# A change to a kernel

A Trainium2 kernel in Tile for eight cores. Each change is traced through the code before it is run; then its result is given, and at the end why.

## The inputs

From the reference program:

~~~python
D_MODEL = 1024
BATCH = 1
SEQ = 128
DEPTH = 1
DEC_BATCH = 1
DEC_SEQ = 1024
PAST_LEN = 128
GRID_W = 64
EPS = 1e-6
D_SSD = 2 * D_MODEL
SSD_HEADDIM = 64
SSD_HEADS = D_SSD // SSD_HEADDIM
SSD_STATE = 128
SSD_GROUPS = 4
SSD_CONV = 3
SSD_CHUNK = 128
BC_W = SSD_GROUPS * SSD_STATE
CONV_CH = D_SSD + 2 * BC_W
D_SGU = D_MODEL
SGU_CHUNK = 128
SGU_GROUP_DIM = 128
SGU_GROUPS = D_SGU // SGU_GROUP_DIM
D_FF = 2816
FFN_CONV = 3
SPLIT_Z = D_SSD
SPLIT_XBC = SPLIT_Z + CONV_CH
SPLIT_DT = SPLIT_XBC + 2 * SSD_HEADS
SPLIT_U = SPLIT_DT + D_SGU
SPLIT_V = SPLIT_U + D_SGU
SPLIT_GA = SPLIT_V + D_MODEL
IN_COLS = SPLIT_GA + D_MODEL
kernel_name = "hybrid_ssd_sgu_convffn_flow_step"
_first_inputs = setup_float32
_narrow_inputs = setup_float32
~~~

The reference program's inputs, by name, type and shape, before any split over the cores:

~~~text
x_prompt: bfloat16 [1, 128, 1024]
x_sample: bfloat16 [1, 1024, 1024]
state_ssd_fwd: bfloat16 [1, 1, 32, 64, 128]
state_ssd_bwd: bfloat16 [1, 1, 32, 64, 128]
c: bfloat16 [1, 1024]
c_ctx: bfloat16 [1024]
w_mod: bfloat16 [1, 1024, 6144]
b_mod: bfloat16 [1, 6144]
norm_mix_pre: bfloat16 [1, 1024]
norm_mix_post: bfloat16 [1, 1024]
norm_ffn_pre: bfloat16 [1, 1024]
norm_ffn_post: bfloat16 [1, 1024]
w_in: bfloat16 [1, 1024, 9280]
ssd_conv_w: bfloat16 [1, 3, 3072]
ssd_conv_b: bfloat16 [1, 3072]
ssd_a_log: bfloat16 [1, 2, 32]
ssd_dt_bias: bfloat16 [1, 2, 32]
ssd_d: bfloat16 [1, 32]
ssd_norm: bfloat16 [1, 2048]
sgu_norm_w: bfloat16 [1, 1024]
sgu_norm_b: bfloat16 [1, 1024]
sgu_w: bfloat16 [1, 8, 128, 128]
sgu_b: bfloat16 [1, 8, 128]
w_branch_ssd: bfloat16 [1, 2048, 1024]
w_branch_sgu: bfloat16 [1, 1024, 1024]
w_out: bfloat16 [1, 1024, 1024]
ffn_w_up: bfloat16 [1, 1024, 5632]
ffn_conv_w: bfloat16 [1, 3, 3, 5632]
ffn_conv_b: bfloat16 [1, 5632]
ffn_w_down: bfloat16 [1, 2816, 1024]
~~~

## The kernel

This version passes the check below. Parts that the changes do not touch are left out, as marked.

~~~python
import ml_dtypes
import numpy as np
import concourse.bass as bass
from concourse import mybir
F32 = mybir.dt.float32
BF = mybir.dt.bfloat16
AF = mybir.ActivationFunctionType
ALU = mybir.AluOpType
GROUPS = [list(range(8))]
ALL8 = ("core_a", "core_b", "hbm")
EPS = 1e-6
NSLOT = 3
def input_shard_spec():
    return {
        "x_prompt": (None, ALL8, None),
        "x_sample": (None, ALL8, None),
        "state_ssd_fwd": (None, None, ALL8, None, None),
        "state_ssd_bwd": (None, None, ALL8, None, None),
        "w_mod": (None, None, ALL8),
        "b_mod": (None, ALL8),
        "ssd_a_log": (None, None, ALL8),
        "ssd_dt_bias": (None, None, ALL8),
        "ssd_d": (None, ALL8),
    }
def _consts():
    k = np.arange(128)[:, None]
    i = np.arange(128)[None, :]
    ident = (k == i)
    tf = (k <= i)
    tb = (k >= i)
# ... lines 31 to 44 stand in the diff
        tc.tile_pool(name="wk", bufs=2) as wk,
        tc.tile_pool(name="wp", bufs=NSLOT) as wp,
        tc.tile_pool(name="psp", bufs=8, space=bass.MemoryType.PSUM) as psp,
    ):
        def P32(name):
            return psp.tile([128, 512], F32, name=name, tag="ps")
        def P16(name):
# ... lines 52 to 129 stand in the diff
        sy.dma_start(out=sgwp[:], in_=ins["sgu_w"][0, :, bass.ds(pid * 16, 16), :].rearrange("g i j -> i g j"))
        sgb = C([1, 8, 144], BF, "sgb")
        sy.dma_start(out=sgb[0:1, :, 0:128], in_=ins["sgu_b"][0:1, :, :])
        sy.dma_start(out=sgb[0:1, :, 128:144], in_=ins["sgu_b"][0:1, :, bass.ds(pid * 16, 16)])
        lnw = C([128, 1024], BF, "lnw", tag="o1")
        lnb = C([128, 1024], BF, "lnb", tag="o2")
        sy.dma_start(out=lnw[:], in_=ins["sgu_norm_w"][0, :].partition_broadcast(128))
        sy.dma_start(out=lnb[:], in_=ins["sgu_norm_b"][0, :].partition_broadcast(128))
# ... lines 138 to 146 stand in the diff
            return w
        w_in2 = w_in[0, :, :]
        wV = [whalf(w_in2, 8, V0 + 512 * i, "wV%d" % i) for i in range(2)]
# ... lines 150 to 174 stand in the diff
            xpv = xps[:, 0:576].rearrange("p (k c) -> p k c", k=4)
            for kk in range(4):
                k = 4 * hf + kk
# ... lines 178 to 199 stand in the diff
                incs = [cc.remote_dma_broadcast_einops(d, a, remote_sem=cc.sems[i], repeat="R p f -> S p R f") for i, (d, a) in enumerate(zip(dst, src))]
                for i, d in enumerate(dst):
                    cc.wait_inc(cc.sems[i], incs[i], acquire=[d])
        def alltoall(dst, src):
            with tc.collective(replica_groups=GROUPS, shared_outs=[dst], sems=1) as cc:
                inc = cc.remote_dma_broadcast_einops(dst, src, remote_sem=cc.sems[0], rearrange="R p S f -> S p R f")
                cc.wait_inc(cc.sems[0], inc, acquire=[dst])
        allgather([mall[:]], [mown[:].rearrange("p j c -> p (j c)")])
# ... lines 208 to 222 stand in the diff
            ks = slice(4 * hf, 4 * hf + 4)
            for c, cs, n in ((1, slice(0, 128), 128), (0, slice(128, 144), 16)):
                v.tensor_tensor(xn[:, ks, cs], xn[:, ks, cs], bc(g1[:, c, ks], n), ALU.mult)
                v.tensor_tensor(hown[:, ks, cs], xn[:, ks, cs], bc(modv(0, c)[:, ks], n), ALU.add)
        allgather([h[:].rearrange("p r k c -> p r (k c)") for h in hall],
                  [hown[:, 4 * i:4 * i + 4, :].rearrange("p k c -> p (k c)") for i in range(2)])
        def expand(m, name, gv=None):
            o = C([128, 8, 144], BF, name)
            for c, cs, n in ((1, slice(0, 128), 128), (0, slice(128, 144), 16)):
                src = gv[:, c, :] if gv is not None else modv(m, c)
                g.tensor_copy(o[:, :, cs], bc(src, n))
            return o
        hp = C([128, 8, 128], BF, "hp")
        for i in range(2):
            v.tensor_copy(hp[:, 4 * i:4 * i + 4, :].rearrange("p k (r c) -> p k r c", c=16), hall[i][:, :, :, 128:144].rearrange("p r k c -> p k r c"))
        def hcols(hset, k, q):
            hx = hset[k // 4]
            if q < 2:
                return hx[:, 4 * q:4 * q + 4, k % 4, 0:128]
            return hx[:, :, k % 4, 128:144]
# ... lines 243 to 245 left out
        QN = (512, 512, 128)
        def pview(ap, q):
            return ap[:, 0:QN[q]].rearrange("p (a b) -> p a b", b=(128 if q < 2 else 16))
        rps = P32("rps")
        t.matmul(rps[:, 0:16], lhsT=ones[0:1, :], rhs=srow[:], start=True, stop=True)
# ... lines 251 to 253 left out
        s.activation(Aneg[:], brow[:, 8:16], AF.Exp)
        v.tensor_scalar(Aneg[:], Aneg[:], -1.0, None, ALU.mult)
        dps = P32("dps")
        for c in range(9):
            for k in range(8):
                t.matmul(dps[:, 8 * c:8 * c + 8], lhsT=hchunk(hall, k, c), rhs=wssd[:, k, 768:776], start=(k == 0), stop=(k == 7))
        dtr = C([128, 2, 9, 4], F32, "dtr")
        for d in range(2):
            v.tensor_tensor(dtr[:, d], dps[:, 0:72].rearrange("p (c d h) -> p d c h", c=9, d=2)[:, d], bc(brow[:, 4 * d:4 * d + 4], 9, 1), ALU.add)
        dab = C([128, 72], F32, "dab")
        dtf = dtr[:].rearrange("p d c h -> p (d c h)")
        v.scalar_tensor_tensor(dab[:], dtf, -1.0, dtf, ALU.mult, ALU.max)
        s.activation(dab[:], dab[:], AF.Exp, scale=-1.0)
        s.activation(dab[:], dab[:], AF.Ln, bias=1.0)
        dt = C([128, 2, 9, 4], F32, "dt")
        v.scalar_tensor_tensor(dt[:].rearrange("p d c h -> p (d c h)"), dtf, 0.0, dab[:], ALU.max, ALU.add)
        a = C([128, 2, 9, 4], F32, "a")
        for d in range(2):
            v.tensor_tensor(a[:, d], dt[:, d], bc(Aneg[:, 4 * d:4 * d + 4], 9, 1), ALU.mult)
        aps = P32("aps")
        a2 = a[:].rearrange("p d c h -> p d (c h)")
        t.matmul(aps[:, 0:36], lhsT=Tf32, rhs=a2[:, 0, :], start=True, stop=True)
        t.matmul(aps[:, 36:72], lhsT=Tb32, rhs=a2[:, 1, :], start=True, stop=True)
        t.matmul(aps[:, 72:144], lhsT=ones32, rhs=a[:].rearrange("p d c h -> p (d c h)"), start=True, stop=True)
        acs = C([128, 72], F32, "acs")
        v.tensor_copy(acs[:], aps[:, 0:72])
        wdec = C([128, 2, 9, 4], F32, "wdec")
        wdf = wdec[:].rearrange("p d c h -> p (d c h)")
        v.tensor_tensor(wdf, aps[:, 72:144], acs[:], ALU.subtract)
        s.activation(wdf, wdf, AF.Exp)
# ... lines 284 to 300 stand in the diff
        def evac(o, i):
            ev[0] += 1
            if ev[0] % 2:
# ... lines 304 to 333 stand in the diff
                t.transpose(tp[:, 128 * j:128 * j + 128], xbc[:, j, cs], ident)
            evac(xB[:, c, :], tp[:, 0:384])
            xw = wk.tile([128, 2, 4, 64], BF, name="xw")
            x4 = xB[:, c, 0:256].rearrange("p (h e) -> p h e", h=4)
            v.tensor_tensor(xw[:], bc(x4, 2, 1), bc(wdec[:, :, c, :], 64, 3), ALU.mult)
            sp = P32("sp")
            if c < 8:
                t.matmul(sp[:], lhsT=xB[:, c, 256:384], rhs=xw[:].rearrange("p d h e -> p (d h e)"), start=True, stop=True)
                s.copy(Sall[:, c].rearrange("p d e -> p (d e)"), sp[:])
            else:
                for d in range(2):
                    for tl in range(2):
# ... lines 346 to 365 stand in the diff
            cs = slice(128 * c, 128 * c + 128)
            R = wk.tile([128, 2, 4, 128], BF, name="R")
            for d, T, eng in ((0, Tf, v), (1, Tb, g)):
                eng.tensor_tensor(R[:, d], bc(T, 4, 1), bc(a[:, d, c, :], 128, 2), ALU.mult)
            cbp = P32("cbp")
            t.matmul(cbp[:, 0:128], lhsT=xbc[:, 2, cs], rhs=xbc[:, 3, cs], start=True, stop=True)
            CB = wk.tile([128, 2, 128], BF, name="CB")
            v.tensor_tensor(CB[:], bc(cbp[:, 0:128], 2, 1), TfTb.rearrange("p (d i) -> p d i", d=2), ALU.mult)
            Dp = P32("Dp")
            Rf = R[:].rearrange("p d h i -> p d (h i)")
# ... lines 376 to 382 stand in the diff
            x4 = xB[:, c, 0:256].rearrange("p (h e) -> p h e", h=4)
            g.tensor_tensor(xd[:], bc(x4, 2, 1), bc(dt[:, :, c, :], 64, 3), ALU.mult)
            if c < 8:
                CE = wk.tile([128, 2, 4, 128], BF, name="CE")
# ... lines 387 to 393 stand in the diff
            nmm = 4 if c < 8 else 2
            for tl in range(2):
                for i in range(nmm):
                    for hh in range(2):
                        h = 2 * tl + hh
                        o = ypv[64 * hh:64 * hh + 64, tl, :]
                        d = i % 2
                        if i < 2:
                            l, r = xd[:, d, h, :], M[:, d, h, :]
                        else:
                            l, r = H[:, c, d, 64 * h:64 * h + 64], CE[:, d, h, :]
                        t.matmul(o, lhsT=l, rhs=r, start=(i == 0), stop=(i == nmm - 1))
            y1 = wk.tile([128, 2, 128], BF, name="y1")
            for tl in range(2):
                v.scalar_tensor_tensor(y1[:, tl, :], xbc[:, tl, cs], Dcol[:, tl:tl + 1], ypv[:, tl, :], ALU.mult, ALU.add)
            if c < 8:
                v.tensor_tensor(ysend[:, c, :, 0:128], y1[:], zs[:, :, cs], ALU.mult)
            else:
                v.tensor_tensor(ysend[:, :, :, 128:144].rearrange("p s t i -> p t s i"), y1[:].rearrange("p t (s i) -> p t s i", s=8),
                                zs[:, :, cs].rearrange("p t (s i) -> p t s i", s=8), ALU.mult)
        alltoall(yall.rearrange("p r t i -> p r (t i)"), ysend.rearrange("p r t i -> p r (t i)"))
        hst2 = C([128, 2, 8, 256], BF, "hst2", tag="A1")
        hstall = [hst2[:, d] for d in range(2)]
        allgather(hstall, [hst[:, d].rearrange("p t n -> p (t n)") for d in range(2)])
        for d in range(2):
# ... lines 419 to 427 stand in the diff
        gw2e = expand(5, "gw2e", gw2)
        sgT = C([128, 8, 144], BF, "sgT")
        for hf in range(2):
            tp = P16("sgp")
            tv = tp[:, 0:576].rearrange("p (k c) -> p k c", k=4)
            for kk in range(4):
                gg = 4 * hf + kk
                t.transpose(tv[:, kk, 0:128], sgw[:, gg, :], ident)
                t.transpose(tv[:, kk, 128:144], sgwp[:, gg, :], ident[0:16, 0:16])
            v.tensor_copy(sgT[:, 4 * hf:4 * hf + 4, :], tv)
        def ln_v(lhs, name):
            vps = [P32("vps%d" % i) for i in range(2)]
            st6 = C([128, 2, 6], F32, name + "st")
# ... lines 441 to 447 left out
            v.tensor_scalar(rv[:], mv[:, 1:2], EPS, None, ALU.add)
            g.tensor_tensor(rv[:], rv[:], half[:, 0:1], ALU.pow)
            vn = C([128, 1024], BF, name, tag=name)
            for i in range(2):
                v.tensor_scalar(vn[:, 512 * i:512 * i + 512], vps[i][:], mv[:, 0:1], rv[:], ALU.subtract, ALU.mult)
            v.tensor_tensor(vn[:], vn[:], lnw[:], ALU.mult)
            v.tensor_tensor(vn[:], vn[:], lnb[:], ALU.add)
# ... lines 455 to 457 left out
        def tok_proj(w, fn):
            for j0 in range(0, 8, 3):
                n = min(3, 8 - j0)
                ps = P32("tk")
                pv = ps[:, 0:144 * n].rearrange("p (j c) -> p j c", c=144)
                for j in range(n):
                    for k in range(8):
                        t.matmul(pv[:, j, :], lhsT=w[(j0 + j) // 4][:, k, 128 * ((j0 + j) % 4):128 * ((j0 + j) % 4) + 128], rhs=hown[:, k, :], start=(k == 0), stop=(k == 7))
                fn(j0, n, pv)
        uT = C([128, 8, 144], BF, "uT", tag="t1")
        tok_proj(wU, lambda j0, n, pv: v.tensor_copy(uT[:, j0:j0 + n, :], pv))
        ysg = C([128, 8, 144], BF, "ysg", tag="t3")
        for j0 in range(0, 8, 3):
            n = min(3, 8 - j0)
            ps = P32("sps")
            pv = ps[:, 0:144 * n].rearrange("p (j c) -> p j c", c=144)
            for j in range(n):
                gg = j0 + j
                t.matmul(pv[:, j, :], lhsT=ones[0:1, :], rhs=sgb[0:1, gg, :], start=True, stop=False)
                t.matmul(pv[:, j, 0:128], lhsT=vns[:, 128 * gg:128 * gg + 128], rhs=sgT[:, gg, 0:128], start=False, stop=False)
                t.matmul(pv[:, j, 128:144], lhsT=vnp[:, 128 * gg:128 * gg + 128], rhs=sgT[:, gg, 128:144], start=False, stop=True)
# ... lines 479 to 486 stand in the diff
        fup = ins["ffn_w_up"]
        for hf in range(2):
            sy.dma_start(out=wup[:, :, 352 * hf:352 * hf + 352], in_=fup[0, :, bass.ds(pid * 352 + 2816 * hf, 352)].rearrange("(k p) n -> p k n", p=128))
        m2 = C([128, 8, 144], BF, "m2", tag="t2")
        for j0 in range(0, 8, 3):
            n = min(3, 8 - j0)
            ps = P32("bgp")
            pv = ps[:, 0:144 * n].rearrange("p (j c) -> p j c", c=144)
# ... lines 495 to 509 stand in the diff
            ps = P32("bsp")
            pv = ps[:, 0:144 * n].rearrange("p (j c) -> p j c", c=144)
            for j in range(n):
                for k in range(16):
                    t.matmul(pv[:, j, :], lhsT=wSS[(j0 + j) // 2][:, k, 128 * ((j0 + j) % 2):128 * ((j0 + j) % 2) + 128], rhs=yw[:, k, :], start=(k == 0), stop=(k == 15))
            v.tensor_tensor(m1[:, j0:j0 + n, :], pv, ga[:, j0:j0 + n, :], ALU.mult)
            v.tensor_tensor(m1[:, j0:j0 + n, :], m1[:, j0:j0 + n, :], m2[:, j0:j0 + n, :], ALU.add)
        mix = C([128, 8, 144], BF, "mix", tag="t1")
        sq1 = C([128, 8, 144], BF, "sq1", tag="sq")
        for j0 in range(0, 8, 3):
            n = min(3, 8 - j0)
            ps = P32("mxp")
            pv = ps[:, 0:144 * n].rearrange("p (j c) -> p j c", c=144)
            for j in range(n):
                for k in range(8):
# ... lines 525 to 544 stand in the diff
        for q in range(3):
            n = 128 if q < 2 else 96
            for r0 in range(0, 8, 4):
                w = wslot("wd%d%d" % (q, r0))[:].rearrange("p (r n) -> p r n", r=4)
                for r1 in range(0, 4, 2):
# ... lines 550 to 565 stand in the diff
        for q in (2,):
            g.memset(gs[q][96:128, :, :], 0.0)
        def grid(u_):
            return u_[:, 0:1188].rearrange("p (r c) -> p r c", c=66)
        for tl in range(3):
            n = 128 if tl < 2 else 96
# ... lines 572 to 578 stand in the diff
                    for k in range(8):
                        t.matmul(pview(ps[0:n, :], q), lhsT=wup[:, k, c0:c0 + n], rhs=hcols(h2all, k, q), start=(k == 0), stop=(k == 7))
                    if q < 2:
# ... lines 582 to 597 stand in the diff
                        s.activation(gel[0:n, cs], ps[0:n, 0:QN[q]], AF.Gelu_apprx_tanh, bias=bcol)
                    else:
                        o = gs[tl][0:n, 4 * q:4 * q + 4, 0:128] if q < 2 else gs[tl][0:n, :, 128:144]
                        v.scalar_tensor_tensor(o, pview(ps[0:n, :], q), bcol, pview(gel[0:n, OFF[q]:OFF[q] + 512], q) if q < 2 else gel[0:n, 1024:1152].rearrange("p (a b) -> p a b", b=16), ALU.add, ALU.mult)
            alltoall(gall[tl], gs[tl][:])
        fps = [P32("fps%d" % i) for i in range(3)]
        for q in range(3):
# ... lines 605 to 607 left out
                    o = fps[j // 3][:, 144 * (j % 3):144 * (j % 3) + 144]
                    t.matmul(o, lhsT=wd[2 * q + r // 4][0:n, r % 4, 128 * j:128 * j + 128], rhs=gall[q][0:n, r, :],
                             start=(q == 0 and r == 0 and j % 3 == 0), stop=(q == 2 and r == 7), skip_group_check=True)
        sq3 = C([128, 8, 144], BF, "sq3", tag="sq")
        ff = C([128, 8, 144], BF, "ff", tag="t3")
        for b in range(3):
            n = min(3, 8 - 3 * b)
# ... lines 615 to 622 stand in the diff
        for k in range(8):
            t.transpose(op[:, 128 * k:128 * k + 128], ff[:, k, 0:128], ident)
            t.transpose(op2[0:16, 128 * k:128 * k + 128], ff[:, k, 128:144], ident)
        of = C([128, 1024], BF, "of", tag="o1")
        ofp = C([16, 1024], BF, "ofp", tag="o2")
        v.tensor_copy(of[:], op[:])
        s.copy(ofp[:], op2[0:16, :])
        oall = [C([128, 8, 512], BF, "oall%d" % i, tag="hall%d" % i) for i in range(2)]
        oallp = C([16, 8, 1024], BF, "oallp", tag="SH")
        allgather([oall[0][:], oall[1][:], oallp[:]], [of[:, 0:512], of[:, 512:1024], ofp[:]])
        for i in range(2):
            sy.dma_start(out=outs[1][0, :, 512 * i:512 * i + 512].rearrange("(r p) f -> p r f", p=128), in_=oall[i][:])
        nc.scalar.dma_start(out=outs[0][0, :, :].rearrange("(r p) f -> p r f", p=16), in_=oallp[:])
~~~

## The check

Each version is built for the chip and then run in the instruction-level simulator with its race detector on. The run must end, and the outputs must be finite and agree with the reference within bounds. A version can fail by a data race, a semaphore race, a deadlock, NaN or inf, wrong values, a read of memory that it has not written, or a refusal by the build. The simulator fills memory that was never written with NaN and refuses most reads of bytes that still belong to an earlier tile. Tile gives a tile its slot at its first write; tiles of one tag take their slots in the order in which the code first writes them, while other ready work may be reordered; a deadlock over slots is found when the kernel is built.

## Change 1, to the kernel above

~~~diff
--- before.py
+++ after.py
@@ -31,14 +31,16 @@
     uf = (k > i)
     ub = (k < i)
     ones = np.ones((128, 128))
-    return np.concatenate([ident, tf, tb, uf, ub, ones], axis=1)
+    sel = [(k == 32 * c + i % 32) & (i < 96) for c in range(4)]
+    mask = (k % 32 == i[:, 0:32])
+    return np.concatenate([ident, tf, tb, uf, ub, ones, *sel, mask], axis=1)
 def kernel(tc, ins, outs):
     nc = tc.nc
     v, s, g, t, sy = nc.vector, nc.scalar, nc.gpsimd, nc.tensor, nc.sync
     cst = _consts()
     cb_d = nc.inline_tensor(cst.astype(ml_dtypes.bfloat16), name="cst_bf")
-    cf_d = nc.inline_tensor(cst[:, [*range(128, 384), *range(640, 768)]].astype(np.float32), name="cst_f32")
-    pid = sy.partition_id()
+    cf_d = nc.inline_tensor(cst[:, [*range(128, 384), *range(640, 768), *range(0, 128)]].astype(np.float32), name="cst_f32")
+    pid = nc.partition_id()
     grp = pid // 2
     with (
         tc.tile_pool(name="cp", bufs=1) as cp,
@@ -52,78 +54,82 @@
             return psp.tile([128, 1024], BF, name=name, tag="ps")
         def C(shape, dt, name, **kw):
             return cp.tile(shape, dt, name=name, **kw)
-        cb = C([128, 768], BF, "cb")
+        cb = C([128, 1312], BF, "cb")
         sy.dma_start(out=cb[:], in_=cb_d[:, :])
         ident, Tf, Tb, Uf, Ub, ones = (cb[:, 128 * i:128 * (i + 1)] for i in range(6))
         TfTb = cb[:, 128:384]
+        sel = [cb[:, 768 + 128 * c:768 + 128 * c + 96] for c in range(4)]
+        msk = cb[0:96, 1280:1312]
+        prowA = C([32, 128], BF, "prowA")
+        prow = C([64, 128], BF, "prow")
+        prow2 = C([64, 128], BF, "prow2")
+        v.memset(prowA[:], 0.0)
+        v.memset(prow[:], 0.0)
+        v.memset(prow2[:], 0.0)
+        def rows(dst, r0, src, eng=sy):
+            n = src.shape[0]
+            eng.dma_start(out=dst[r0:r0 + n, 0:src.shape[1]], in_=src)
+        def vec(name, w=128):
+            ap = ins[name]
+            ap = ap[0, :] if len(ap.shape) == 2 else ap[:]
+            return ap.rearrange("(k p) -> k p", p=w)
+        rows(prowA, 0, vec("c_ctx"))
+        rows(prowA, 8, vec("c"))
+        rows(prowA, 16, vec("norm_mix_pre"))
+        rows(prowA, 24, vec("b_mod"))
         xs_in = C([128, 1024], BF, "xs_in", tag="o1")
         xp_in = C([16, 1024], BF, "xp_in", tag="o2")
         sy.dma_start(out=xs_in[:], in_=ins["x_sample"][0, :, :])
         sy.dma_start(out=xp_in[:], in_=ins["x_prompt"][0, :, :])
-        prow = C([128, 128], BF, "prow")
-        prow2 = C([128, 128], BF, "prow2")
-        g.memset(prow[:], 0.0)
-        g.memset(prow2[:], 0.0)
-        def rows(dst, r0, src):
-            n = src.shape[0]
-            sy.dma_start(out=dst[r0:r0 + n, 0:src.shape[1]], in_=src)
-        def vec(name, w=128):
-            ap = ins[name]
-            ap = ap[0, :] if len(ap.shape) == 2 else ap[:]
-            return ap.rearrange("(k p) -> k p", p=w)
-        rows(prow, 0, vec("c_ctx"))
-        rows(prow, 8, vec("c"))
-        rows(prow, 16, vec("norm_mix_pre"))
-        rows(prow, 48, vec("b_mod"))
-        wmod = C([128, 8, 768], BF, "wmod", tag="A1")
+        wmod = C([128, 8, 768], BF, "wmod", tag="SH")
         for kk in range(0, 8, 2):
             sy.dma_start(out=wmod[:, kk:kk + 2, :], in_=ins["w_mod"][0, 128 * kk:128 * (kk + 2), :].rearrange("(k p) n -> p k n", p=128))
-        rows(prow, 24, vec("norm_mix_post"))
-        rows(prow, 32, vec("norm_ffn_pre"))
-        rows(prow, 40, vec("norm_ffn_post"))
-        rows(prow, 54, vec("ssd_norm"))
-        cwt, cbt = ins["ssd_conv_w"], ins["ssd_conv_b"]
-        for tap in range(3):
-            rows(prow, 70 + 2 * tap, cwt[0, tap, bass.ds(pid * 256, 256)].rearrange("(k p) -> k p", p=128))
-        rows(prow, 76, cwt[0, :, bass.ds(grp * 128 + 2048, 128)])
-        rows(prow, 79, cwt[0, :, bass.ds(grp * 128 + 2560, 128)])
-        rows(prow, 82, cbt[0, bass.ds(pid * 256, 256)].rearrange("(k p) -> k p", p=128))
-        rows(prow, 84, cbt[0:1, bass.ds(grp * 128 + 2048, 128)])
-        rows(prow, 85, cbt[0:1, bass.ds(grp * 128 + 2560, 128)])
         srow = C([1, 16], BF, "srow")
-        sy.dma_start(out=srow[0:1, 0:8], in_=ins["ssd_dt_bias"][0:1, :, :].rearrange("o d h -> o (d h)"))
-        sy.dma_start(out=srow[0:1, 8:16], in_=ins["ssd_a_log"][0:1, :, :].rearrange("o d h -> o (d h)"))
-        cf = C([128, 384], F32, "cf")
-        sy.dma_start(out=cf[:], in_=cf_d[:, :])
-        Tf32, Tb32, ones32 = cf[:, 0:128], cf[:, 128:256], cf[:, 256:384]
+        s.dma_start(out=srow[0:1, 0:8], in_=ins["ssd_dt_bias"][0:1, :, :].rearrange("o d h -> o (d h)"))
+        s.dma_start(out=srow[0:1, 8:16], in_=ins["ssd_a_log"][0:1, :, :].rearrange("o d h -> o (d h)"))
+        cf = C([128, 512], F32, "cf")
         w_in = ins["w_in"]
         wssd = C([128, 8, 776], BF, "wssd", tag="wssd")
         def win(c0, n):
             return w_in[0, :, bass.ds(c0, n) if not isinstance(c0, int) else slice(c0, c0 + n)].rearrange("(k p) n -> p k n", p=128)
         sy.dma_start(out=wssd[:, :, 768:772], in_=win(pid * 4 + 5120, 4))
         sy.dma_start(out=wssd[:, :, 772:776], in_=win(pid * 4 + 5152, 4))
+        sy.dma_start(out=wssd[:, :, 256:512], in_=win(pid * 256 + 2048, 256))
         sy.dma_start(out=wssd[:, :, 512:640], in_=win(grp * 128 + 4096, 128))
         sy.dma_start(out=wssd[:, :, 640:768], in_=win(grp * 128 + 4608, 128))
-        sy.dma_start(out=wssd[:, :, 256:512], in_=win(pid * 256 + 2048, 256))
         sy.dma_start(out=wssd[:, :, 0:256], in_=win(pid * 256, 256))
-        h0 = C([128, 4, 128], BF, "h0")
-        sy.dma_start(out=h0[:, 0:2, :], in_=ins["state_ssd_fwd"][0, 0, :, :, :].rearrange("(t a) p n -> (a p) t n", a=2))
-        sy.dma_start(out=h0[:, 2:4, :], in_=ins["state_ssd_bwd"][0, 0, :, :, :].rearrange("(t a) p n -> (a p) t n", a=2))
+        sy.dma_start(out=cf[:], in_=cf_d[:, :])
+        Tf32, Tb32, ones32, id32 = (cf[:, 128 * i:128 * i + 128] for i in range(4))
+        cwt, cbt = ins["ssd_conv_w"], ins["ssd_conv_b"]
+        for tap in range(3):
+            rows(prow, 40 + 2 * tap, cwt[0, tap, bass.ds(pid * 256, 256)].rearrange("(k p) -> k p", p=128), s)
+        rows(prow, 46, cwt[0, :, bass.ds(grp * 128 + 2048, 128)], s)
+        rows(prow, 49, cwt[0, :, bass.ds(grp * 128 + 2560, 128)], s)
+        rows(prow, 52, cbt[0, bass.ds(pid * 256, 256)].rearrange("(k p) -> k p", p=128), s)
+        rows(prow, 54, cbt[0:1, bass.ds(grp * 128 + 2048, 128)], s)
+        rows(prow, 55, cbt[0:1, bass.ds(grp * 128 + 2560, 128)], s)
+        rows(prow, 0, vec("norm_mix_post"), s)
+        rows(prow, 8, vec("norm_ffn_pre"), s)
+        rows(prow, 16, vec("norm_ffn_post"), s)
+        rows(prow, 24, vec("ssd_norm"), s)
         Dcol = C([128, 2], BF, "Dcol")
         for a in range(2):
             for tt in range(2):
                 hh = 2 * tt + a
-                sy.dma_start(out=Dcol[64 * a:64 * a + 64, tt:tt + 1], in_=ins["ssd_d"][0, hh:hh + 1].partition_broadcast(64))
+                s.dma_start(out=Dcol[64 * a:64 * a + 64, tt:tt + 1], in_=ins["ssd_d"][0, hh:hh + 1].partition_broadcast(64))
+        h0 = C([128, 4, 128], BF, "h0")
+        sy.dma_start(out=h0[:, 0:2, :], in_=ins["state_ssd_fwd"][0, 0, :, :, :].rearrange("(t a) p n -> (a p) t n", a=2))
+        sy.dma_start(out=h0[:, 2:4, :], in_=ins["state_ssd_bwd"][0, 0, :, :, :].rearrange("(t a) p n -> (a p) t n", a=2))
         fcw = ins["ffn_conv_w"]
         for hf in range(2):
             base = 2816 * hf
             w9 = fcw[0, :, :, bass.ds(pid * 352 + base, 352)].rearrange("a b c -> (a b) c")
             for q in range(2):
-                rows(prow2, 27 * hf + 9 * q, w9[:, 128 * q:128 * q + 128])
-            rows(prow2, 27 * hf + 18, w9[:, 256:352])
+                rows(prow2, 27 * hf + 9 * q, w9[:, 128 * q:128 * q + 128], g)
+            rows(prow2, 27 * hf + 18, w9[:, 256:352], g)
             b1 = ins["ffn_conv_b"][0:1, bass.ds(pid * 352 + base, 352)]
-            rows(prow2, 54 + 3 * hf, b1[:, 0:256].rearrange("o (k p) -> (o k) p", p=128))
-            rows(prow2, 54 + 3 * hf + 2, b1[:, 256:352])
+            rows(prow2, 54 + 3 * hf, b1[:, 0:256].rearrange("o (k p) -> (o k) p", p=128), g)
+            rows(prow2, 54 + 3 * hf + 2, b1[:, 256:352], g)
         sgw = C([128, 8, 128], BF, "sgw", tag="vns")
         sy.dma_start(out=sgw[:], in_=ins["sgu_w"][0, :, :, :].rearrange("g i j -> i g j"))
         sgwp = C([16, 8, 128], BF, "sgwp", tag="vnp")
@@ -138,9 +144,10 @@
         U0, V0, GA0, GB0 = 5184, 6208, 7232, 8256
         def wslot(name):
             return wp.tile([128, 4096], BF, name=name, tag="w")
-        def whalf(src, K, c0, name):
+        def whalf(src, K, c0, name, tag=None):
             n = 4096 // K
-            w = wslot(name)[:].rearrange("p (k n) -> p k n", k=K)
+            w = wslot(name) if tag is None else C([128, 4096], BF, name, tag=tag)
+            w = w[:].rearrange("p (k n) -> p k n", k=K)
             st = K // 2
             for kk in range(0, K, st):
                 sy.dma_start(out=w[:, kk:kk + st, :], in_=src[128 * kk:128 * (kk + st), c0:c0 + n].rearrange("(k p) n -> p k n", p=128))
@@ -150,25 +157,33 @@
         wU = [whalf(w_in2, 8, U0 + 512 * i, "wU%d" % i) for i in range(2)]
         wGA = [whalf(w_in2, 8, GA0 + 512 * i, "wGA%d" % i) for i in range(2)]
         wGB = [whalf(w_in2, 8, GB0 + 512 * i, "wGB%d" % i) for i in range(2)]
-        wSG = [whalf(ins["w_branch_sgu"][0, :, :], 8, 512 * i, "wSG%d" % i) for i in range(2)]
+        wSG = [whalf(ins["w_branch_sgu"][0, :, :], 8, 512 * i, "wSG%d" % i, "wssd" if i == 0 else None) for i in range(2)]
         wSS = [whalf(ins["w_branch_ssd"][0, :, :], 16, 256 * i, "wSS%d" % i) for i in range(4)]
-        wWO = [whalf(ins["w_out"][0, :, :], 8, 512 * i, "wWO%d" % i) for i in range(2)]
-        half = C([128, 144], F32, "half")
+        wWO = [whalf(ins["w_out"][0, :, :], 8, 512 * i, "wWO%d" % i, "hall%d" % i) for i in range(2)]
+        half = C([128, 2], F32, "half")
         v.memset(half[:], -0.5)
-        def rsqrt_mean(ps_ap, n, name, cols=144):
-            var = C([128, cols], F32, name + "_v", tag="var%d" % cols)
-            v.tensor_scalar(var[:], ps_ap, 1.0 / n, EPS, ALU.mult, ALU.add)
-            r = C([128, cols], F32, name)
-            g.tensor_tensor(r[:], var[:], half[:, 0:cols], ALU.pow)
-            return r
+        def rsqrt_mean(sq, nk, n, name, sc=1.0):
+            ps = P32("sumps")
+            for cols, cnt, o in ((slice(0, 128), 128, 0), (slice(128, 144), 16, 1)):
+                for k in range(nk):
+                    t.matmul(ps[0:cnt, o:o + 1], lhsT=sq[:, k, cols], rhs=ones[:, 0:1], start=(k == 0), stop=(k == nk - 1))
+            r = C([128, 2], F32, name)
+            v.memset(r[:], 1.0)
+            for cnt, o in ((128, 0), (16, 1)):
+                v.tensor_scalar(r[0:cnt, o:o + 1], ps[0:cnt, o:o + 1], sc / n, EPS, ALU.mult, ALU.add)
+            g.tensor_tensor(r[:], r[:], half[:], ALU.pow)
+            rb = P32("rbps")
+            t.matmul(rb[:, 0:128], lhsT=r[:, 0:1].to_broadcast([128, 128]), rhs=id32, start=True, stop=True)
+            t.matmul(rb[:, 128:144], lhsT=r[0:16, 1:2].to_broadcast([16, 128]), rhs=id32[0:16, 0:16], start=True, stop=True)
+            return rb[:, 0:144]
         def bc(ap, n, pos=2):
             return ap.unsqueeze(pos).to_broadcast([*ap.shape[:pos], n, *ap.shape[pos:]])
         pps = P16("pps")
-        t.transpose(pps[:, 0:128], prow[:], ident)
-        pc = C([128, 128], F32, "pc")
-        v.tensor_copy(pc[:], pps[:, 0:128])
+        t.transpose(pps[:, 0:32], prowA[:], ident[0:32, 0:32])
+        pcA = C([128, 32], F32, "pcA")
+        v.tensor_copy(pcA[:], pps[:, 0:32])
         csil = C([128, 2, 8], BF, "csil")
-        s.activation(csil[:], pc[:, 0:16].rearrange("p (c k) -> p c k", c=2), AF.Silu)
+        s.activation(csil[:], pcA[:, 0:16].rearrange("p (c k) -> p c k", c=2), AF.Silu)
         xT = C([128, 8, 144], BF, "xT")
         for hf in range(2):
             xps = P16("xps")
@@ -178,22 +193,17 @@
                 t.transpose(xpv[:, kk, 0:128], xs_in[:, 128 * k:128 * k + 128], ident)
                 t.transpose(xpv[:, kk, 128:144], xp_in[:, 128 * k:128 * k + 128], ident[0:16, 0:16])
             s.copy(xT[:, 4 * hf:4 * hf + 4, :], xpv)
-        def ones_sum(sq, n):
-            ps = P32("sumps")
-            for k in range(n):
-                t.matmul(ps[:, 0:144], lhsT=ones, rhs=sq[:, k, :], start=(k == 0), stop=(k == n - 1))
-            return ps[:, 0:144]
         sq0 = C([128, 8, 144], BF, "sq0", tag="sq")
         v.tensor_tensor(sq0[:], xT[:], xT[:], ALU.mult)
-        rs0 = rsqrt_mean(ones_sum(sq0, 8), 1024, "rs0")
+        rs0 = rsqrt_mean(sq0, 8, 1024, "rs0")
         xn = C([128, 8, 144], BF, "xn", tag="t1")
-        v.tensor_tensor(xn[:], xT[:], bc(rs0[:], 8, 1), ALU.mult)
+        v.tensor_tensor(xn[:], xT[:], bc(rs0, 8, 1), ALU.mult)
         mps = P32("mps")
         for j in range(6):
             for k in range(8):
                 t.matmul(mps[:, 2 * j:2 * j + 2], lhsT=wmod[:, k, 128 * j:128 * j + 128], rhs=csil[:, :, k], start=(k == 0), stop=(k == 7))
         mown = C([128, 6, 2], F32, "mown")
-        v.tensor_tensor(mown[:], mps[:, 0:12].rearrange("p (j c) -> p j c", c=2), bc(pc[:, 48:54], 2), ALU.add)
+        v.tensor_tensor(mown[:], mps[:, 0:12].rearrange("p (j c) -> p j c", c=2), bc(pcA[:, 24:30], 2), ALU.add)
         mall = C([128, 8, 12], F32, "mall")
         def allgather(dst, src):
             with tc.collective(replica_groups=GROUPS, shared_outs=[d for d in dst], sems=len(dst)) as cc:
@@ -208,15 +218,15 @@
         mt = mall[:].rearrange("p r (j c) -> p (r j) c", c=2)
         def modv(m, c):
             return mt[:, 8 * m:8 * m + 8, c]
-        def gain(m, wcol, plus1, name):
+        def gain(m, wc, plus1, name, sc=1.0):
             o = C([128, 2, 8], F32, name)
             for c in range(2):
                 if plus1:
-                    v.scalar_tensor_tensor(o[:, c, :], modv(m, c), 1.0, pc[:, wcol:wcol + 8], ALU.add, ALU.mult)
+                    v.scalar_tensor_tensor(o[:, c, :], modv(m, c), 1.0, wc, ALU.add, ALU.mult)
                 else:
-                    v.tensor_tensor(o[:, c, :], modv(m, c), pc[:, wcol:wcol + 8], ALU.mult)
+                    v.scalar_tensor_tensor(o[:, c, :], modv(m, c), sc, wc, ALU.mult, ALU.mult)
             return o
-        g1 = gain(1, 16, True, "g1")
+        g1 = gain(1, pcA[:, 16:24], True, "g1")
         hown = C([128, 8, 144], BF, "hown")
         hall = [C([128, 8, 4, 144], BF, "hall%d" % i, tag="hall%d" % i) for i in range(2)]
         for hf in range(2):
@@ -284,17 +294,21 @@
         v.tensor_tensor(wdf, wdf, dt[:].rearrange("p d c h -> p (d c h)"), ALU.mult)
         cdec = C([128, 2, 9, 4], F32, "cdec")
         s.activation(cdec[:].rearrange("p d c h -> p (d c h)"), aps[:, 72:144], AF.Exp)
+        ppsB = P16("ppsB")
+        t.transpose(ppsB[:, 0:64], prow[:], ident[0:64, 0:64])
+        pc = C([128, 64], F32, "pc")
+        v.tensor_copy(pc[:], ppsB[:, 0:64])
         dg1 = C([128, 4, 3, 128], BF, "dg1")
         for tl in range(4):
             for tap in range(3):
-                col = 70 + 2 * tap + tl if tl < 2 else 76 + 3 * (tl - 2) + tap
+                col = 40 + 2 * tap + tl if tl < 2 else 46 + 3 * (tl - 2) + tap
                 v.tensor_scalar(dg1[:, tl, tap, :], ident, pc[:, col:col + 1], None, ALU.mult)
         pre = C([128, 4, 1156], BF, "pre", tag="pre")
         for c0 in (0, 1025, 1155):
             n = 2 if c0 == 1025 else 1
             v.memset(pre[:, :, c0:c0 + n], 0.0)
         xbc = C([128, 4, 1152], BF, "xbc", tag="xbc")
-        zs = C([128, 2, 1152], BF, "zs")
+        zs = C([128, 2, 1152], BF, "zs", tag="zs")
         PRE0 = (1, 513, 1027)
         OFF = (0, 512, 1024)
         ev = [0]
@@ -304,30 +318,37 @@
                 v.tensor_copy(o, i)
             else:
                 s.copy(o, i)
-        for tl, c0 in ((0, 256), (1, 384), (2, 512), (3, 640)):
-            for q in range(3):
-                ps = P32("pj")
-                for k in range(8):
-                    t.matmul(pview(ps, q), lhsT=wssd[:, k, c0:c0 + 128], rhs=hcols(hall, k, q), start=(k == 0), stop=(k == 7))
-                evac(pre[:, tl, PRE0[q]:PRE0[q] + QN[q]], ps[:, 0:QN[q]])
-            for q in range(3):
-                ps = P32("cv")
-                for tap in range(3):
-                    o = PRE0[q] - 1 + tap
-                    t.matmul(ps[:, 0:QN[q]], lhsT=dg1[:, tl, tap, :], rhs=pre[:, tl, o:o + QN[q]], start=(tap == 0), stop=(tap == 2))
-                col = 82 + tl
-                s.activation(xbc[:, tl, OFF[q]:OFF[q] + QN[q]], ps[:, 0:QN[q]], AF.Silu, bias=pc[:, col:col + 1])
-        for tl in range(2):
-            for q in range(3):
-                ps = P32("pz")
-                for k in range(8):
-                    t.matmul(pview(ps, q), lhsT=wssd[:, k, 128 * tl:128 * tl + 128], rhs=hcols(hall, k, q), start=(k == 0), stop=(k == 7))
-                s.activation(zs[:, tl, OFF[q]:OFF[q] + QN[q]], ps[:, 0:QN[q]], AF.Silu)
         xB = C([128, 9, 384], BF, "xB", tag="xB")
         SH = C([128, 2, 8, 2, 256], BF, "SH", tag="SH")
         Sall, H = SH[:, 0], SH[:, 1]
         hst = C([128, 2, 2, 128], BF, "hst")
-        for c in [8, *range(8)]:
+        hps = P16("hps")
+        for j in range(4):
+            t.transpose(hps[:, 128 * j:128 * j + 128], h0[:, j, :], ident)
+        hcur = C([128, 2, 256], F32, "hcur")
+        v.tensor_copy(hcur[:].rearrange("p d e -> p (d e)"), hps[:, 0:512])
+        last_silu = [None]
+        def recur(d, c, last=False):
+            v.tensor_copy(H[:, c, d, :], hcur[:, d, :])
+            if last:
+                return
+            h4 = hcur[:, d, :].rearrange("p (h e) -> p h e", h=4)
+            v.tensor_tensor(h4, h4, bc(cdec[:, d, c, :], 64, 2), ALU.mult)
+            v.tensor_tensor(hcur[:, d, :], hcur[:, d, :], Sall[:, c, d, :], ALU.add)
+        def proj(c0, q, fn):
+            ps = P32("pj")
+            for k in range(8):
+                t.matmul(pview(ps, q), lhsT=wssd[:, k, c0:c0 + 128], rhs=hcols(hall, k, q), start=(k == 0), stop=(k == 7))
+            fn(ps[:, 0:QN[q]])
+        def conv(tl, pieces, o):
+            ps = P32("cv")
+            c = 0
+            for p0, n in pieces:
+                for tap in range(3):
+                    t.matmul(ps[:, c:c + n], lhsT=dg1[:, tl, tap, :], rhs=pre[:, tl, p0 - 1 + tap:p0 - 1 + tap + n], start=(tap == 0), stop=(tap == 2))
+                c += n
+            last_silu[0] = s.activation(xbc[:, tl, o:o + c], ps[:, 0:c], AF.Silu, bias=pc[:, 52 + tl:53 + tl])
+        def state(c):
             tp = P16("tp")
             cs = slice(128 * c, 128 * c + 128)
             for j in range(3):
@@ -346,20 +367,35 @@
                         o = 128 * (2 * d + tl)
                         t.matmul(sp[:, o:o + 128], lhsT=xw[:, d, 2 * tl:2 * tl + 2, :].rearrange("p h e -> p (h e)"), rhs=xB[:, c, 256:384], start=True, stop=True)
                 v.tensor_copy(hst[:].rearrange("p d t n -> p (d t n)"), sp[:])
-        hps = P16("hps")
-        for j in range(4):
-            t.transpose(hps[:, 128 * j:128 * j + 128], h0[:, j, :], ident)
-        hcur = C([128, 2, 256], F32, "hcur")
-        v.tensor_copy(hcur[:].rearrange("p d e -> p (d e)"), hps[:, 0:512])
-        for st in range(8):
-            for d, eng in ((0, v), (1, g)):
-                c = st if d == 0 else 7 - st
-                eng.tensor_copy(H[:, c, d, :], hcur[:, d, :])
-                if st == 7:
-                    continue
-                h4 = hcur[:, d, :].rearrange("p (h e) -> p h e", h=4)
-                eng.tensor_tensor(h4, h4, bc(cdec[:, d, c, :], 64, 2), ALU.mult)
-                eng.tensor_tensor(hcur[:, d, :], hcur[:, d, :], Sall[:, c, d, :], ALU.add)
+        XC = ((0, 256), (1, 384), (2, 512), (3, 640))
+        def silu_z(tl, q):
+            def f(ps):
+                last_silu[0] = s.activation(zs[:, tl, OFF[q]:OFF[q] + QN[q]], ps, AF.Silu)
+            proj(128 * tl, q, f)
+        for tl, c0 in XC:
+            proj(c0, 0, lambda ps: evac(pre[:, tl, 1:513], ps))
+            conv(tl, [(1, 384)], 0)
+        for c in range(3):
+            state(c)
+            recur(0, c)
+        for tl, c0 in XC:
+            proj(c0, 1, lambda ps: evac(pre[:, tl, 513:1025], ps))
+            proj(c0, 2, lambda ps: evac(pre[:, tl, 1027:1155], ps))
+            conv(tl, [(385, 512)], 384)
+            conv(tl, [(897, 128), (1027, 128)], 896)
+        for q in range(3):
+            for tl in range(2):
+                silu_z(tl, q)
+        for c in (7, 6, 5, 4, 3):
+            state(c)
+            recur(1, c)
+        for c in (2, 1, 0):
+            recur(1, c, c == 0)
+        for c in (3, 4, 5, 6, 7):
+            recur(0, c, c == 7)
+        state(8)
+        def after_silu(i):
+            tc.add_manual_dep(i.ins, last_silu[0].ins.name, mybir.DependencyInfo(mybir.DependencyClass.NoSync, mybir.DependencyReason.DATA), reason="act table")
         yy2 = C([128, 2, 8, 2, 144], BF, "yy2", tag="pre")
         ysend, yall = yy2[:, 0], yy2[:, 1]
         for c in [8, *range(8)]:
@@ -376,7 +412,7 @@
             t.matmul(Dp[:], lhsT=Uf, rhs=Rf[:, 0, :], start=True, stop=False)
             t.matmul(Dp[:], lhsT=Ub, rhs=Rf[:, 1, :], start=False, stop=True)
             L = wk.tile([128, 4, 128], BF, name="L")
-            s.activation(L[:].rearrange("p h i -> p (h i)"), Dp[:], AF.Exp)
+            after_silu(s.activation(L[:].rearrange("p h i -> p (h i)"), Dp[:], AF.Exp))
             M = wk.tile([128, 2, 4, 128], BF, name="M")
             v.tensor_tensor(M[:], bc(L[:], 2, 1), bc(CB[:], 4, 2), ALU.mult)
             xd = wk.tile([128, 2, 4, 64], BF, name="xd")
@@ -387,7 +423,7 @@
                 for d in range(2):
                     Ap = P32("Ap")
                     t.matmul(Ap[:], lhsT=ones, rhs=Rf[:, d, :], start=True, stop=True)
-                    s.activation(CE[:, d].rearrange("p h i -> p (h i)"), Ap[:], AF.Exp)
+                    after_silu(s.activation(CE[:, d].rearrange("p h i -> p (h i)"), Ap[:], AF.Exp))
                 v.tensor_tensor(CE[:].rearrange("p d h i -> p (d h) i"), CE[:].rearrange("p d h i -> p (d h) i"), bc(xbc[:, 3, cs], 8, 1), ALU.mult)
             yp = P32("yp")
             ypv = yp[:, 0:256].rearrange("p (t i) -> p t i", t=2)
@@ -419,9 +455,9 @@
             nc.scalar.dma_start(out=outs[2 + d][0, 0, :, :, :].rearrange("(q a) p n -> (a p) q n", a=2),
                                 in_=hstall[d].rearrange("p r (t n) -> p (r t) n", t=2))
         s1 = None
-        gw1 = gain(2, 24, False, "gw1")
-        g2 = gain(4, 32, True, "g2")
-        gw2 = gain(5, 40, False, "gw2")
+        gw1 = gain(2, pc[:, 0:8], False, "gw1", 0.5)
+        g2 = gain(4, pc[:, 8:16], True, "g2")
+        gw2 = gain(5, pc[:, 16:24], False, "gw2")
         gw1e = expand(2, "gw1e", gw1)
         g2e = expand(4, "g2e", g2)
         s2e = expand(3, "s2e")
@@ -479,8 +515,8 @@
             v.tensor_tensor(ysg[:, j0:j0 + n, :], pv, uT[:, j0:j0 + n, :], ALU.mult)
         ga = C([128, 8, 144], BF, "ga", tag="ga")
         gb = C([128, 8, 144], BF, "gb", tag="gb")
-        tok_proj(wGA, lambda j0, n, pv: s.activation(ga[:, j0:j0 + n, :], pv, AF.Sigmoid))
-        tok_proj(wGB, lambda j0, n, pv: s.activation(gb[:, j0:j0 + n, :], pv, AF.Sigmoid))
+        tok_proj(wGA, lambda j0, n, pv: s.activation(ga[:, j0:j0 + n, :], pv, AF.Tanh, scale=0.5))
+        tok_proj(wGB, lambda j0, n, pv: s.activation(gb[:, j0:j0 + n, :], pv, AF.Tanh, scale=0.5))
         wdv = ins["ffn_w_down"][0, :, :].rearrange("(r q) n -> q r n", q=352)
         wd = []
         wup = C([128, 8, 704], BF, "wup", tag="wssd")
@@ -495,15 +531,15 @@
             for j in range(n):
                 for k in range(8):
                     t.matmul(pv[:, j, :], lhsT=wSG[(j0 + j) // 4][:, k, 128 * ((j0 + j) % 4):128 * ((j0 + j) % 4) + 128], rhs=ysg[:, k, :], start=(k == 0), stop=(k == 7))
-            v.tensor_tensor(m2[:, j0:j0 + n, :], pv, gb[:, j0:j0 + n, :], ALU.mult)
+            v.scalar_tensor_tensor(m2[:, j0:j0 + n, :], gb[:, j0:j0 + n, :], 1.0, pv, ALU.add, ALU.mult)
         yv = yall.rearrange("p r t i -> p (r t) i")
         yq = C([128, 2, 16, 144], BF, "yq", tag="xbc")
         ysq, yw = yq[:, 0], yq[:, 1]
         g.tensor_tensor(ysq, yv, yv, ALU.mult)
         for k in range(16):
-            v.tensor_scalar(yw[:, k, :], yv[:, k, :], pc[:, 54 + k:55 + k], None, ALU.mult)
-        rsy = rsqrt_mean(ones_sum(ysq, 16), 2048, "rsy")
-        v.tensor_tensor(ga[:], ga[:], bc(rsy[:], 8, 1), ALU.mult)
+            v.tensor_scalar(yw[:, k, :], yv[:, k, :], pc[:, 24 + k:25 + k], None, ALU.mult)
+        rsy = rsqrt_mean(ysq, 16, 2048, "rsy")
+        v.scalar_tensor_tensor(ga[:], ga[:], 1.0, bc(rsy, 8, 1), ALU.add, ALU.mult)
         m1 = C([128, 8, 144], BF, "m1", tag="m1")
         for j0 in range(0, 8, 3):
             n = min(3, 8 - j0)
@@ -525,20 +561,20 @@
                     t.matmul(pv[:, j, :], lhsT=wWO[(j0 + j) // 4][:, k, 128 * ((j0 + j) % 4):128 * ((j0 + j) % 4) + 128], rhs=m1[:, k, :], start=(k == 0), stop=(k == 7))
             s.activation(sq1[:, j0:j0 + n, :], pv, AF.Square)
             v.tensor_tensor(mix[:, j0:j0 + n, :], pv, gw1e[:, j0:j0 + n, :], ALU.mult)
-        rs1 = rsqrt_mean(ones_sum(sq1, 8), 1024, "rs1")
+        rs1 = rsqrt_mean(sq1, 8, 1024, "rs1", 0.25)
         x1 = C([128, 8, 144], BF, "x1")
-        v.tensor_tensor(mix[:], mix[:], bc(rs1[:], 8, 1), ALU.mult)
+        v.tensor_tensor(mix[:], mix[:], bc(rs1, 8, 1), ALU.mult)
         v.tensor_tensor(x1[:], mix[:], xT[:], ALU.add)
         sq2 = C([128, 8, 144], BF, "sq2", tag="sq")
         v.tensor_tensor(sq2[:], x1[:], x1[:], ALU.mult)
         x1g = C([128, 8, 144], BF, "x1g", tag="t3")
         v.tensor_tensor(x1g[:], x1[:], g2e[:], ALU.mult)
-        rs2 = rsqrt_mean(ones_sum(sq2, 8), 1024, "rs2")
+        rs2 = rsqrt_mean(sq2, 8, 1024, "rs2")
         h2 = C([128, 8, 144], BF, "h2", tag="t2")
         h2all = [C([128, 8, 4, 144], BF, "h2all%d" % i, tag="hall%d" % i) for i in range(2)]
         for hf in range(2):
             ks = slice(4 * hf, 4 * hf + 4)
-            v.tensor_tensor(x1g[:, ks, :], x1g[:, ks, :], bc(rs2[:], 4, 1), ALU.mult)
+            v.tensor_tensor(x1g[:, ks, :], x1g[:, ks, :], bc(rs2, 4, 1), ALU.mult)
             v.tensor_tensor(h2[:, ks, :], x1g[:, ks, :], s2e[:, ks, :], ALU.add)
         allgather([h[:].rearrange("p r k c -> p r (k c)") for h in h2all],
                   [h2[:, 4 * i:4 * i + 4, :].rearrange("p k c -> p (k c)") for i in range(2)])
@@ -550,16 +586,23 @@
                     sy.dma_start(out=w[0:n, r1:r1 + 2, :], in_=wdv[128 * q:128 * q + n, r0 + r1:r0 + r1 + 2, :])
                 wd.append(w)
         pps2 = P16("pps2")
-        t.transpose(pps2[:, 0:128], prow2[:], ident)
+        t.transpose(pps2[:, 0:64], prow2[:], ident[0:64, 0:64])
         pc2 = C([128, 64], F32, "pc2")
+        pc2b = C([128, 64], BF, "pc2b")
         v.tensor_copy(pc2[:], pps2[:, 0:64])
-        dg2 = C([128, 6, 9, 128], BF, "dg2", tag="A1")
-        for tl in range(6):
-            for tap in range(9):
-                g.tensor_scalar(dg2[:, tl, tap, :], ident, pc2[:, 9 * tl + tap:9 * tl + tap + 1], None, ALU.mult)
-        upt = C([128, 6, 18 * 66 + 130], BF, "upt", tag="SH")
+        v.tensor_copy(pc2b[:], pps2[:, 0:64])
+        wst = P32("wst")
+        for c in range(4):
+            t.matmul(wst[0:96, 54 * c:54 * c + 54], lhsT=sel[c], rhs=pc2b[:, 0:54], start=True, stop=True)
+        wsv = wst[0:96, 0:216].rearrange("p (c i y x) -> p c i y x", c=4, i=6, y=3)
+        wsb = C([96, 6, 3, 4], BF, "wsb")
+        for dx in range(3):
+            ps_ = slice(32 * dx, 32 * dx + 32)
+            v.tensor_copy(wsb[ps_].rearrange("p i y c -> p c i y"), wsv[ps_, :, :, :, dx])
+        st2 = C([96, 72, 32], BF, "st2")
+        v.tensor_tensor(st2[:], bc(msk, 72, 1), bc(wsb[:].rearrange("p i y c -> p (i y c)"), 32), ALU.mult)
+        upt = C([128, 3, 18 * 66 + 130], BF, "upt", tag="xbc")
         g.memset(upt[:], 0.0)
-        ups = [upt[:, i] for i in range(6)]
         gs = [C([128, 8, 144], BF, "gs%d" % i, tag=("ga", "gb", "m1")[i]) for i in range(3)]
         gallt = C([128, 3, 8, 144], BF, "gallt", tag="xB")
         gall = [gallt[:, i] for i in range(3)]
@@ -572,7 +615,8 @@
             gel = wk.tile([128, 1152], BF, name="gel")
             for hf in range(2):
                 ti = 3 * hf + tl
-                u_ = ups[ti]
+                it = 2 * tl + hf
+                u_ = upt[:, it % 3]
                 c0 = 352 * hf + 128 * tl
                 for q in range(3):
                     ps = P32("upp")
@@ -582,16 +626,21 @@
                         evac(grid(u_)[0:n, 1 + 8 * q:9 + 8 * q, 1:65], ps[0:n, :].rearrange("p (r c) -> p r c", c=64))
                     else:
                         evac(u_[0:n, 1189:1317], ps[0:n, 0:128])
+                Z = C([96, 4, 1318], BF, "Z%d" % it, tag=("SH", "A1", "pre")[it % 3])
+                for dx in range(3):
+                    for c in range(n // 32):
+                        sy.dma_start(out=Z[32 * dx:32 * dx + 32, c, 0:1316], in_=u_[32 * c:32 * c + 32, dx:dx + 1316])
                 for q in range(3):
                     ps = P32("fcv")
-                    if q < 2:
-                        for i in range(9):
-                            dy, dx = i // 3, i % 3
-                            t.matmul(ps[0:n, :].rearrange("p (r c) -> p r c", c=64), lhsT=dg2[0:n, ti, i, 0:n],
-                                     rhs=grid(u_)[0:n, 8 * q + dy:8 * q + dy + 8, dx:dx + 64], start=(i == 0), stop=(i == 8))
-                    else:
-                        for i in range(3):
-                            t.matmul(ps[0:n, 0:128], lhsT=dg2[0:n, ti, 3 + i, 0:n], rhs=u_[0:n, 1188 + i:1316 + i], start=(i == 0), stop=(i == 2))
+                    for c in range(n // 32):
+                        zg = Z[:, c, 0:1188].rearrange("p (r c) -> p r c", c=66)
+                        o = ps[32 * c:32 * c + 32, :]
+                        if q < 2:
+                            for dy in range(3):
+                                t.matmul(o.rearrange("p (r c) -> p r c", c=64), lhsT=st2[:, 12 * ti + 4 * dy + c, :],
+                                         rhs=zg[:, 8 * q + dy:8 * q + dy + 8, 0:64], start=(dy == 0), stop=(dy == 2), tile_position=(0, 32 * c))
+                        else:
+                            t.matmul(o[:, 0:128], lhsT=st2[:, 12 * ti + 4 + c, :], rhs=Z[:, c, 1188:1316], start=True, stop=True, tile_position=(0, 32 * c))
                     bcol = pc2[0:n, 54 + ti:55 + ti]
                     cs = slice(OFF[q], OFF[q] + QN[q])
                     if hf == 0:
@@ -615,8 +664,8 @@
             pv = fps[b][:, 0:144 * n].rearrange("p (j c) -> p j c", c=144)
             s.activation(sq3[:, 3 * b:3 * b + n, :], pv, AF.Square)
             v.tensor_tensor(ff[:, 3 * b:3 * b + n, :], pv, gw2e[:, 3 * b:3 * b + n, :], ALU.mult)
-        rs3 = rsqrt_mean(ones_sum(sq3, 8), 1024, "rs3")
-        v.tensor_tensor(ff[:], ff[:], bc(rs3[:], 8, 1), ALU.mult)
+        rs3 = rsqrt_mean(sq3, 8, 1024, "rs3")
+        v.tensor_tensor(ff[:], ff[:], bc(rs3, 8, 1), ALU.mult)
         v.tensor_tensor(ff[:], ff[:], x1[:], ALU.add)
         op = P16("op")
         op2 = P16("op2")
~~~

### Trace

1. The hunks in order.
 - Constants: four `sel` blocks and `mask` (768 to 1312 columns); `cf` gains an identity; `pid` comes from `nc`.
 - Inputs: `prow` is split into `prowA` (32 rows) and `prow` (64 rows); `wmod` moves from tag "A1" to "SH"; some loads go to the `s` and `g` queues.
 - `whalf` gains `tag`: `wSG[0]` takes "wssd", `wWO[i]` takes "hall0"/"hall1".
 - `rsqrt_mean`: one-column sums, pow on `[128,2]`, spread back by matmul into PSUM.
 - `gain` takes a column AP and a factor.
 - SSD: `proj`, `conv`, `state`, `recur`; a manual dependency on Exp.
 - Gates: Sigmoid becomes Tanh.
 - FFN conv: `st2`, `upt` with 3 slots (tag "xbc"), `Z` tiles in "SH", "A1", "pre".

2. Constants. `ident` to `ones` take 768 columns, `sel` 4*128 = 512, `mask` 32: 1312 in all, equal to `cb`. `msk = cb[0:96, 1280:1312]` starts at 768+512. `cf` is 256+128+128 = 512 columns, with `id32` last. This closes.

3. Parameter rows. `prowA` holds 0-7, 8-15, 16-23 and `b_mod` at 24-29 (768/128 = 6 rows); `bc(pcA[:, 24:30], 2)` matches. In `prow` the norms take 0, 8, 16 and 24-39, conv weights 40-45, 46-48 and 49-51, biases 52-55. For `tl` = 3, `46 + 3*(tl-2) + tap` gives 49-51, and the bias column `52 + tl` gives 55. Unwritten rows come from the memsets. No disagreement.

4. `rsqrt_mean`. With 128 tokens, `lhsT=sq[:, k, 0:128]`, `rhs=ones[:, 0:1]` sums over partitions into `ps[0:128, 0:1]`; the 16 others go to `ps[0:16, 1:2]`. Does the second group's start damage the first? The Trainium skill (PSUM) says that a start clears bits over the bank and quadrants, not data, and the first group has finished. `r` is memset to 1.0, so the unused cells are finite under pow. `lhsT=r[:, 0:1].to_broadcast([128, 128])` with `id32` gives `out[m, n] = r[n]`, and the K=16 matmul does the same. The returned PSUM operand is the only PSUM tensor input of each reading Vector instruction: `xT`, `mix`, `x1g`, `ff` and `ga` lie in SBUF. Closed.

5. Gate scaling. Sigmoid(x) = 0.5*(1+tanh(x/2)), so `(gb+1)*pv` and `(ga+1)*rsy` are each twice the old value. `m1` is doubled, its square is quadrupled, `sc=0.25` restores the mean, and `gw1` carries 0.5. Values agree.

6. SSD order. First trip: `proj(c0, 0)` writes `pre` 1-512 and `conv(tl, [(1, 384)], 0)` reads 0-385, with 0 from the memset. Then chunks 0-2 get `state` and `recur(0, c)`. The second pass fills 513-1024 and 1027-1154; `(897, 128)` reads up to 1025 and `(1027, 128)` reads 1026-1155, both with zeroed borders. Backward runs 7, 6, 5, 4, 3, then 2, 1, 0; forward finishes with 3 to 7. Each `recur` uses a `Sall[:, c]` that `state(c)` wrote earlier. `H` is stored before the update, as before. This closes.

7. FFN conv. `it % 3` gives `upt` slots 0, 1, 2, 0, 1, 2. The zero borders of a slot are never overwritten, since the evacuations write only rows 1-16, columns 1-64, and 1189-1316. `Z` reads `dx:dx+1316`, at most 2+1316 = 1318, the width of `upt`. For `n` = 96, three `c` are written and three read. For a prompt read `Z[:, c, 1188:1316]`, block `dx` holds `u_[1188+dx ...]`, the old tap. The stationary `st2[:, 12*ti + 4*dy + c, :]` is [96, 32]; output partitions start at 32c, which matches the column tile. No fault found.

8. Tag "wssd". First writes in code order: `wssd` (the `win` loads), then `wSG[0]`, then `wup`. Can `wSG[0]` starve `wssd`? No: `wssd` comes first, and its last readers, the `proj` calls, need nothing from `wSG[0]`. `wup` waits for the `bgp` matmuls, which stand later in the code than its loads but do not read `wup`. That wait can be met by running other ready work first.

9. Tags "SH", "A1", "pre". "SH": `wmod`, `SH`, `Z0`, `Z3`, `oallp`. "A1": `hst2`, `Z1`, `Z4`. "pre": `pre`, `yy2`, `Z2`, `Z5`. Each predecessor's readers come before the successor's producers in dataflow. Closed.

10. Tags "hall0" and "hall1". The new line is `wWO = [whalf(ins["w_out"][0, :, :], 8, 512 * i, "wWO%d" % i, "hall%d" % i) for i in range(2)]`. Inside `whalf`, `C([128, 4096], BF, name, tag=tag)` is followed at once by `sy.dma_start(out=w[:, kk:kk + st, :], ...)`. So the first write of `wWO[0]` stands before `rsqrt_mean` is even defined.
 `hall` is created later, `C([128, 8, 4, 144], BF, "hall%d" % i, tag="hall%d" % i)`, and first written by the `allgather` that sends `hown`. Pool `cp` has `bufs=1`: one slot per tag.
 Is `hall` perhaps first in the slot? First writes of one tag follow code order, so slot hall0 goes to `wWO[0]`, then `hall[0]`, then `h2all[0]`, then `oall[0]`; hall1 likewise.

11. What does `hall[0]` then wait for? It waits for the release of `wWO[0]`, after its last reader: `t.matmul(pv[:, j, :], lhsT=wWO[(j0 + j) // 4]..., rhs=m1[:, k, :], ...)`.
 `m1` is written from the `bsp` matmuls with `rhs=yw[:, k, :]`. `yw` comes from `yv`, a view of `yall`, filled by `alltoall(yall, ysend)`.
 `ysend` comes from `y1` and `zs`; `zs` is written by `silu_z` through `proj`, whose `rhs=hcols(hall, k, q)` reads `hall`. So `hall[0]` waits for `wWO[0]`'s readers, and those need `hall[0]`.

12. Can reordering break the circle? The `w_out` loads depend only on a DRAM input and on a free slot. Delaying them behind the all-gather would mean first-writing `hall[0]` ahead of `wWO[0]` in the same tag, which the code-order rule excludes. A second slot would help, but `bufs=1`. In the earlier version `wWO` came from `wslot`, last in tag "w" before the `wd` tiles, with no link to `hall`. The circle is closed on every schedule.

13. Remaining place: `after_silu` adds ordering from the last Silu, after `state(8)`, to later Exp instructions. Read that way, no loop arises, because no Silu in that section needs those Exps.

14. Weighing. The arithmetic in steps 2 to 9 holds. The one fault is the slot circle of steps 10 to 12, certain on every schedule and met while slots are handed out. The forecast is a deadlock over tags "hall0"/"hall1", reported at build.

Verdict before the run: it deadlocks (chance of passing: 5 in 100).

### Result

The version deadlocked.

~~~text
concourse.bass_interp.DeadlockException: Deadlock detected!
Tile wU1_196 (needed by I-197, InstDMACopy from kernel.py::153) is waiting for a slot of tag 'w' of pool 'wp' (bufs=3); all of that tag's slots are held by wU0_193, wV0_187, wV1_190.
Tile wSG0_211 (needed by I-212, InstDMACopy from kernel.py::153) is waiting for a slot of tag 'wssd' of pool 'cp' (bufs=1); all of that tag's slots are held by wssd_138.
Tile hall0_354 (needed by I-364, InstRemoteDMABroadcastHostgenTriggerAnt from kernel.py::209) is waiting for a slot of tag 'hall0' (without tag= or offset=, a tile's tag is its name) of pool 'cp' (bufs=1); all of that tag's slots are held by wWO0_229.
Tile hall1_355 (needed by I-364, InstRemoteDMABroadcastHostgenTriggerAnt from kernel.py::209) is waiting for a slot of tag 'hall1' (without tag= or offset=, a tile's tag is its name) of pool 'cp' (bufs=1); all of that tag's slots are held by wWO1_232.
If the tiles on a line above must be live at the same time, raise bufs= for their tag or give some of them another tag.
Core 0, ins I-200, InstDMACopy from kernel.py::153 deadlocked waiting for instruction I-197, InstDMACopy from kernel.py::153 to start in instruction I-200
Core 0, ins I-201, InstDMACopy from kernel.py::153 deadlocked waiting for instruction I-197, InstDMACopy from kernel.py::153 to start in instruction I-201
Core 0, ins I-216, InstDMACopy from kernel.py::153 deadlocked waiting for instruction I-209, InstDMACopy from kernels/tile_own_3
~~~

## Trying a fix

Steps 10 to 12 found it: wWO0_229 and wWO1_232 hold the slots that hall0_354 and hall1_355 need. The lines for wU1_196 and wSG0_211 follow from it. The `wWO` loads need a place between the first writes of `hall` and `h2all`; the message is cut.

~~~diff
--- before.py
+++ after.py
@@ -160,5 +160,4 @@
         wSG = [whalf(ins["w_branch_sgu"][0, :, :], 8, 512 * i, "wSG%d" % i, "wssd" if i == 0 else None) for i in range(2)]
         wSS = [whalf(ins["w_branch_ssd"][0, :, :], 16, 256 * i, "wSS%d" % i) for i in range(4)]
-        wWO = [whalf(ins["w_out"][0, :, :], 8, 512 * i, "wWO%d" % i, "hall%d" % i) for i in range(2)]
         half = C([128, 2], F32, "half")
         v.memset(half[:], -0.5)
@@ -518,4 +517,5 @@
         tok_proj(wGA, lambda j0, n, pv: s.activation(ga[:, j0:j0 + n, :], pv, AF.Tanh, scale=0.5))
         tok_proj(wGB, lambda j0, n, pv: s.activation(gb[:, j0:j0 + n, :], pv, AF.Tanh, scale=0.5))
+        wWO = [whalf(ins["w_out"][0, :, :], 8, 512 * i, "wWO%d" % i, "hall%d" % i) for i in range(2)]
         wdv = ins["ffn_w_down"][0, :, :].rearrange("(r q) n -> q r n", q=352)
         wd = []
~~~

Each tag now runs `hall`, `wWO`, `h2all`, `oall`. `wWO` waits only for readers of `hall`, and `h2all` for the `mxp` matmuls, which come before it in dataflow. Tag sizes stay: 8192 bytes of weights in a slot of 9216. `wSG0` still waits behind `wssd`, whose readers can now run. What remains is a fault that the build stop hid, in the step-0 stationary operands, the 32-column conv tiles or the queue changes. Chance of passing: 80 in 100.

The patched version passed the check.

The run confirms that the later place of the `wWO` loads removes the circle; the patched version was not run on a chip. The patch cures the fault for the check and keeps the tags `hall0` and `hall1`. It gives up loading `w_out` ahead of `hall`. By the code, another line between the first writes of `hall` and `h2all`, before the `mxp` matmuls, would close no circle over these tags either. "`wWO` waits only for readers of `hall`": the loads also stand in line on `sy`. That the line for `wU1_196` follows rests on readers of `wV` partly in left-out lines.

## Why change 1 failed

The rule that decides the case stands in the check's text: Tile gives a slot at a tile's first write, and the tiles of one tag are first written in code order. With one slot per tag in pool `cp`, an early load therefore keeps the slot from every later tile until its own last reader has run.

The earlier kernel was protected because `wWO` came from `wslot`, in the tag "w" of another pool, so that `hall` was the first tile in its tags.

On a chip, nothing happens: the build stops while the instructions are being ordered.

On a chip. The build stops while the instructions are being ordered, so no program exists and nothing reaches a chip.

The trace in hindsight. Steps 10 to 12 decided it. Three steps contain false words. Step 12, "depend only on a DRAM input and on a free slot": the loads are also in line on `sy`. Step 6, "Each `recur` uses a `Sall[:, c]`": of 16 calls, the two with `last` true return before reading it, so 14 do. Step 9, "Each predecessor's readers come before the successor's producers in dataflow": the output stores that read `hst2` feed nothing, and the convolution matmuls on `Z0` feed nothing that the loads of `Z3` read; the same holds for `Z1` and `Z4`, and for `Z2` and `Z5`. No data path orders those pairs; the wait for the slot does, and it closes no circle because those readers need nothing from the later tile. None of the three changes the outcome. Step 13's "Read that way" guessed at the direction of the manual dependency; the patched version passes with that code, as with the arithmetic and tags of steps 2 to 9.

To carry over. When a tile is given a tag with one slot, list that tag's tiles in code order of first write and check that no write or read of a tile needs anything, directly or through other work, from a later tile in the list.
